# A change to a kernel

A Trainium2 kernel in raw Bass. Each change is traced through the code before it is run; then its result is given, and at the end why.

## The inputs

From the reference program:

~~~python
D_MODEL = 1024
BATCH = 1
SEQ = 256
DEPTH = 2
CHUNK = 64
SSM_WIDTH = D_MODEL // 4
SSM_GROUP = 16
SSM_GROUPS = SSM_WIDTH // SSM_GROUP
SSM_STATE = 64
GMLP_WIDTH = D_MODEL // 4
GMLP_HEADS = 4
GMLP_HEAD_DIM = GMLP_WIDTH // GMLP_HEADS
GMLP_WINDOW = 128
DIFF_WIDTH = D_MODEL // 2
DIFF_HEADS = 4
DIFF_VDIM = DIFF_WIDTH // DIFF_HEADS
DIFF_QK_DIM = DIFF_VDIM // 2
MIX_WIDTH = SSM_WIDTH + GMLP_WIDTH + DIFF_WIDTH
IN_COLS = SSM_WIDTH + 2 * GMLP_WIDTH + 3 * DIFF_WIDTH
D_FF = ((8 * D_MODEL // 3 + 127) // 128) * 128
CONV_WIDTH = 3
ROPE_THETA = 10000.0
Q_BLOCK = 128
EPS = 1e-6
DEPTH_2 = 1
HEAD_DIM = 64
BRANCH_WIDTH = D_MODEL // 2
A_GROUPS = ((128, 1), (512, 4), (2048, 16))
A_HEADS = BRANCH_WIDTH // HEAD_DIM
B_HEADS = BRANCH_WIDTH // HEAD_DIM
B_KV_HEADS = B_HEADS // 4
M_HEADS = 4
M_HEAD_DIM = BRANCH_WIDTH // M_HEADS
N_MEM = 256
GRID_W = 64
NORM_EPS = 1e-6
NEG_INF = -1e30
N_BRANCHES = 3
A_QKV = 3 * len(A_GROUPS) * A_HEADS * HEAD_DIM
def setup_inputs(seed=0):
    out = dict(first_inputs(seed))
    for name, value in second_inputs(seed + 1).items():
        if name != "x":
            out[name + "_2"] = value
    return out
def setup_inputs(seed=0):
    import zlib
    import numpy as np
    out = dict(_drawn_inputs(seed))
    spreads = {}
    factors = {'ssm_a_re': 64.0,
     'ssm_a_im': 22.256,
     'ssm_log_dt': 25.032,
     'ssm_b_re': 30.064,
     'ssm_b_im': 31.32,
     'ssm_c_re': 30.632,
     'ssm_c_im': 32.224,
     'ssm_b_glu': 46.296,
     'gmlp_v_g': 5.421,
     'gmlp_b_s': 4.666,
     'q_norm_g': 4.05,
     'k_norm_g': 4.53,
     'lambda_k1': 8.0,
     'subln_g': 3.681,
     'ffn_norm_g': 2.832,
     'b_merge_2': 14.395,
     'q_norm_2': 40.289,
     'k_norm_2': 58.074,
     'g_mem_2': 22.798,
     'conv_b': 2.998,
     'g_pre_2': 3.488,
     'w_br_a_2': 8.0,
     'g_post_2': 8.0}
    for name, (base, spread) in spreads.items():
        noise = np.random.default_rng([zlib.crc32(name.encode()), seed]).standard_normal(out[name].shape)
        drawn = base * np.exp(spread * noise) if base else spread * noise
        out[name] = __import__('jax').numpy.asarray(drawn.astype(out[name].dtype))
    for name, factor in factors.items():
        out[name] = (out[name] * factor).astype(out[name].dtype)
    return out
~~~

## The kernel

This version passes the check below. Parts that the changes do not touch are left out, as marked.

~~~python
from contextlib import ExitStack
import math
import numpy as np
import concourse.bass as bass
from concourse import mybir
P = 128
TOK, TT = 256, 2
D, KD = 1024, 8
LAYERS = 2
GROUPS, GCH, STATE = 16, 16, 64
ST = GROUPS * STATE // P
QKD, VD, DH = 64, 128, 4
# ... lines 13 to 24 left out
for _l in range(LAYERS):
    CHUNKS += [(f"ssm_u{_l}", 8, 256), (f"q{_l}", 8, 512), (f"k{_l}", 8, 512), (f"v{_l}", 8, 512),
               (f"gmlp{_l}", 8, 512), (f"out{_l}_0", 8, 512), (f"out{_l}_1", 8, 512)]
# ... lines 28 to 37 left out
def chunk(name):
    return NAMES.index(name)
def end_pair(name):
    c = chunk(name)
    return FIRST[c] + PAIRS[c]
# ... lines 43 to 47 left out
for _l in range(LAYERS):
# ... lines 49 to 52 left out
    EMPTIED[f"gmlp{_l}"] = [("vn_ready", 2 * _l + 2), ("ug_ready", 2 * _l + 2)]
# ... lines 54 to 83 left out
def build(nc, weights, x, mem, cols, rows, lams, bmerge, consts, amask, bexp, cexp, wst, wglu, out, upto=99):
    with ExitStack() as ctx:
# ... lines 86 to 88 left out
        def sem(name):
            if name not in sems:
                sems[name] = ctx.enter_context(nc.semaphore(name))
            return sems[name]
# ... lines 93 to 111 left out
        hss = sbt(ctx, "hss", [P, 16])
        hr = sbt(ctx, "hr", [P, 2, 16])
# ... lines 114 to 137 left out
        ropeq = sbt(one, "ropeq", [P, 4, TT, QKD])
# ... lines 139 to 157 left out
        hsq = sbt(mix, "hsq", [P, TT, 512])
# ... lines 159 to 314 left out
        def post_rotate(eng, l, s, products):
            mine = [x for x in range(ST) if (x in POOL_POST) == (s in POOL_POST)]
            name = "state_ready_pool" if s in POOL_POST else "state_ready"
            before = len(mine) * l + mine.index(s)
# ... lines 319 to 336 left out
        def _(pe):
# ... lines 338 to 360 left out
            def project(name, fm=False, xh=xth, xl=xtl, ready=None, pairs=None):
                c = chunk(name)
                _, n_k, cw = CHUNKS[c]
                banks = [PJ[BUF[c]][:, 0, :], PJ[BUF[c]][:, 1, :]]
                before = [i for i in range(c) if BUF[i] == BUF[c]]
                per = 1024 // cw
                for j in (range(PAIRS[c]) if pairs is None else pairs):
                    if j == 0 and before:
                        for s, n in EMPTIED[NAMES[before[-1]]]:
                            pe.wait_ge(sem(s), n)
                    if ready:
                        pe.wait_ge(ready[0], ready[1] + (j + 1) * ready[2])
                    m = pair_products(FIRST[c] + j, j * per, banks, fm, xh, xl, cw, n_k - 1)
                    m.then_inc(pair_used, 1)
# ... lines 375 to 379 left out
                if n >= 2:
                    aux_free_before_norm(n)
                for t in range(TT):
                    pe.wait_ge(sem("xn_ready"), 2 * n + t + 1)
                    for f in range(KD):
                        o = AUX[f // 2][:, (f % 2) * TOK + t * P:(f % 2) * TOK + (t + 1) * P]
                        m = pe.transpose(o, xn[:, t, f * P:(f + 1) * P], ident)
                        if t == 1 and f % 2 == 1:
                            m.then_inc(sem("xt_tr"), 1)
            def aux_free_before_norm(n):
                if n in (2, 4):
                    l = n // 2 - 1
                    pe.wait_ge(sem("mix_lo"), 4 * (l + 1))
            norm_transposes(0)
            project("km", fm=True, ready=(sem("xt_lo"), 0, 2))
            project("vm")
            norm_transposes(1)
            for l in range(LAYERS):
                if l > 0:
                    norm_transposes(1 + 2 * l)
                xt = (sem("xt_lo"), 8 * (1 + 2 * l), 4)
                project(f"ssm_u{l}", fm=True, ready=xt)
                pe.wait_ge(sem("bex_landed"), 16 * (l + 1))
                pe.wait_ge(sem("u_ready"), l + 1)
                pe.wait_ge(sem("xt_lo"), 8 * (2 + 2 * l))
                for s in range(ST):
                    if s >= 4:
                        pe.wait_ge(sem("bu_ready"), ST * l + s - 3)
                    q = slice(32 * (s % 4), 32 * (s % 4) + 32)
                    for c in range(2):
                        m = pe.matmul(AUX[s % 4][:, c * TOK:(c + 1) * TOK], bex[q, c, s // 4, :], uT[q, s // 4, :],
                                      start=(c == 0), stop=True, skip_group_check=True)
                    m.then_inc(sem("bu_done"), 1)
                project(f"q{l}")
                project(f"k{l}")
                def head_transposes(which, banks, n):
                    pe.wait_ge(sem("bu_ready"), ST * (l + 1))
                    pe.wait_ge(sem("rope_ready"), 4 * (2 * l + which + 1))
                    for h in range(DH):
                        for t in range(TT):
                            o = banks[h // 2][:, (h % 2) * TOK + t * P:(h % 2) * TOK + (t + 1) * P]
                            m = pe.transpose(o, xn[:, t, which * 512 + h * P:which * 512 + (h + 1) * P], ident)
                    m.then_inc(sem("qk_tr"), 1)
# ... lines 423 to 429 stand in the diff
                    if b == 2:
                        pe.wait_ge(sem("da_exp"), 16 * l + EXPS[0])
                    for c, bank in enumerate(DBANKS[b]):
                        pe.matmul(bank[:, :], identb[:, :], maskb[:, t, :], start=True, stop=False, skip_group_check=True)
                    for i, h in enumerate(heads):
                        for c, bank in enumerate(DBANKS[b]):
                            m = pe.matmul(bank[:, i * n:(i + 1) * n], qT[c * QKD:(c + 1) * QKD, h, t * P:(t + 1) * P],
                                          kT[c * QKD:(c + 1) * QKD, h, 0:n], start=False, stop=True, skip_group_check=True)
                    m.then_inc(sem("da_sc"), 1)
                def prob_transposes(b):
                    pe.wait_ge(sem("da_w"), 3 * l + b + 1)
                    if b == 2:
                        pe.wait_ge(sem("da_pt"), 3 * l + 1)
                    for i in range(4):
                        m = pe.transpose(PJ[buf(f"v{l}")][:, b % 2, i * P:(i + 1) * P], sm[:, b % 2, 1, i * P:(i + 1) * P], ident)
                    m.then_inc(sem("da_tr"), 1)
                def values(b):
                    t, heads = DB[b]
                    pe.wait_ge(sem("da_pt"), 3 * l + b + 1)
                    for i, h in enumerate(heads):
                        for k in range(t + 1):
                            m = pe.matmul(PJ[buf(f"gmlp{l}")][:, t, h * VD:(h + 1) * VD], pT[:, b % 2, i * (t + 1) + k, :],
                                          v_sb[:, k, h * VD:(h + 1) * VD], start=(k == 0), stop=(k == t), skip_group_check=True)
                    m.then_inc(sem("da_pv"), 1)
                pe.wait_ge(sem("qk_ev"), 4 * (l + 1))
                pe.wait_ge(sem("v_ready"), 2 * (l + 1))
                if l == 0:
# ... lines 457 to 463 stand in the diff
                    pe.wait_ge(sem(s), n)
                values(0)
                prob_transposes(1)
                values(1)
                prob_transposes(2)
                values(2)
                pe.wait_ge(sem("vn_ready"), 2 * (l + 1))
                pe.wait_ge(sem("wst_ready"), l + 1)
                pe.wait_ge(sem("da_exp"), 16 * (l + 1))
                for h in range(4):
                    m = pe.matmul(T0[:, h * P:(h + 1) * P], wsts[:, h, :], md_vn(h), start=(h == 0), stop=True,
                                  skip_group_check=True)
                m.then_inc(sem("sgu_done"), 1)
                pe.wait_ge(sem("cex_ready"), 2 * (l + 1))
                for ct in range(2):
                    for j in range(4):
                        s = 4 * ct + j
                        mine = [x for x in range(ST) if (x in POOL_POST) == (s in POOL_POST)]
                        pe.wait_ge(sem("state_ready_pool" if s in POOL_POST else "state_ready"), 2 * (len(mine) * l + mine.index(s) + 1))
                        for c in range(2):
                            m = pe.matmul(T1[32 * j:32 * j + 32, ct * TOK:(ct + 1) * TOK], cex[:, c, s, :], bu[:, s, c, :],
                                          start=(c == 0), stop=(c == 1), skip_group_check=True)
                m.then_inc(sem("y_done"), 1)
                pe.wait_ge(sem("sgu_ready"), 4 * (l + 1))
                for f in range(2):
                    for t in range(TT):
                        m = pe.transpose(S0[:, f * TOK + t * P:f * TOK + (t + 1) * P], xn[:, t, 512 + f * P:512 + (f + 1) * P], ident)
                m.then_inc(sem("mix_tr"), 1)
                pe.wait_ge(sem("diff_ready"), 2 * (l + 1))
                for f in range(4):
                    for t in range(TT):
                        bank = (S1, T0)[f // 2]
                        m = pe.transpose(bank[:, (f % 2) * TOK + t * P:(f % 2) * TOK + (t + 1) * P],
                                         xn[:, t, f * P:(f + 1) * P], ident)
                m.then_inc(sem("mix_tr"), 1)
                pe.wait_ge(sem("wglu_landed"), 16 * (l + 1))
                pe.wait_ge(sem("gelu_ready"), 2 * (l + 1))
                pe.wait_ge(sem("mix_lo"), 4 * l + 1)
                for f in range(2):
                    for k in range(2):
                        m = pe.matmul(S0[:, f * TOK:(f + 1) * TOK], wglus[:, k, f * P:(f + 1) * P], md_g(k),
                                      start=(f == 0 and k == 0), stop=(k == 1), skip_group_check=True)
                m.then_inc(sem("glu_done"), 1)
                pe.wait_ge(sem("mix_lo"), 4 * (l + 1))
                project(f"out{l}_0")
                project(f"out{l}_1")
                norm_transposes(2 + 2 * l)
                xt = (sem("xt_lo"), 8 * (2 + 2 * l), 2)
                for j in range(UNITS):
                    project(f"up{l}_{j}", fm=True, ready=xt)
                for i in range(2):
                    project(f"down{l}_{i}", xh=hth, xl=htl, ready=None if i else (sem("ht_lo"), UNITS * l, 1))
# ... lines 516 to 518 left out
            project("mq", fm=True, ready=(sem("xt_lo"), 40, 2))
            project("bq")
            project("bkv")
            project("gb")
# ... lines 523 to 533 left out
            project("gm")
# ... lines 535 to 563 left out
            for c, nm in enumerate(A_CHUNKS):
                for j in range(4):
                    project(nm, pairs=[j])
# ... lines 567 to 612 left out
            for n in range(24):
                project(f"mg{n // 4}", pairs=[n % 4])
# ... lines 615 to 638 left out
            for nm in BRANCH_ORDER:
                b = "bma".index(nm[0])
                project("br" + nm, xh=oth[:, 4 * b:4 * b + 4, :], xl=otl[:, 4 * b:4 * b + 4, :],
# ... lines 642 to 651 left out
            project("wo0", ready=(sem("m_lo"), 0, 1))
            project("wo1")
        @block.scalar
        def _(act):
            at = [0]
            def hi_upto(n):
                while at[0] < min(n, stop_pair):
                    p = at[0]
                    act.wait_ge(raw_landed[p % RAW], 16 * (p // RAW + 1))
                    if p >= RING:
                        act.wait_ge(pair_used, p - RING + 1)
                    act.activation(whi[:, p % RING, :], raw[:, p % RAW, :], ACT.Copy).then_inc(hi_ready, 1)
                    at[0] += 1
# ... lines 665 to 673 left out
                g, o = NORM_GAIN[n]
                for f in range(KD):
                    if f % 2 == 0:
                        act.wait_ge(sem("xt_tr"), 4 * n + f // 2 + 1)
                    act.activation(xth[:, f, :], AUX[f // 2][:, (f % 2) * TOK:(f % 2 + 1) * TOK], ACT.Copy,
                                   scale=col(g, o + f, 1)).then_inc(sem("xt_hi"), 1)
            for t in range(TT):
                act.wait_ge(sem(f"mem_landed{t}"), 16)
                for half in range(2):
                    squares(0, xn, t, half)
            hi_upto(2)
            act.wait_ge(sem("x_landed"), 16)
            for t in range(TT):
                for half in range(2):
                    squares(1, xres, t, half)
            act.wait_ge(sem("col_landed"), 16)
            norm_hi(0)
            act.activation(sp_[:, 0, :], col("ldt"), ACT.Exp).then_inc(sem("par_a"), 1)
            hi_upto(end_pair("km") - 2)
            act.wait_ge(sem("par_d"), 1)
            act.activation(sp_[:, 3, :], sp_[:, 1, :], ACT.Exp).then_inc(sem("par_a"), 1)
            act.activation(lamv[:, 2:4], lamv[:, 0:2], ACT.Exp).then_inc(sem("par_a"), 1)
            act.activation(lamv[:, 6:8], lamv[:, 4:6], ACT.Exp).then_inc(sem("par_a"), 1)
            act.activation(sp_[:, 6, :], sp_[:, 5, :], ACT.Sin).then_inc(sem("par_a"), 1)
            act.activation(sp_[:, 7, :], sp_[:, 5, :], ACT.Sin, scale=0.5).then_inc(sem("par_a"), 1)
            hi_upto(end_pair("km") + 1)
            for t in range(TT):
                act.wait_ge(pair_used, end_pair("km"))
                act.copy(kmT[:, 2 * t:2 * t + 2, :], PJ[0][:, t, :]).then_inc(sem("mem_ev"), 1)
            hi_upto(end_pair("vm") + 1)
            for t in range(TT):
                act.wait_ge(pair_used, end_pair("vm"))
                act.copy(vm[:, t, :], PJ[1][:, t, :]).then_inc(sem("mem_ev"), 1)
            for l in range(LAYERS):
                act.wait_ge(pair_used, FIRST[chunk(f"ssm_u{l}")])
                norm_hi(1 + 2 * l)
                hi_upto(end_pair(f"ssm_u{l}") + 2)
                if l == 0:
                    act.wait_ge(sem("par_d"), 1)
                for s in range(ST):
                    act.wait_ge(sem("bu_done"), ST * l + s + 1)
                    act.copy(bu[:, s, :, :], AUX[s % 4][:, :]).then_inc(sem("bu_ready"), 1)
                    if s % 2:
# ... lines 717 to 735 stand in the diff
                    m.then_inc(sem("v_ready"), 1)
                act.wait_ge(sem("qk_tr"), 2 * l + 2)
                act.copy(kT[:, 0:2, :], T0[:, :]).then_inc(sem("qk_ev"), 1)
                act.copy(kT[:, 2:4, :], T1[:, :]).then_inc(sem("qk_ev"), 1)
                c = chunk(f"gmlp{l}")
                hi_upto(end_pair(f"gmlp{l}") + 2)
                act.wait_ge(pair_used, FIRST[c] + PAIRS[c])
                act.wait_ge(sem("ssq_ready"), n_sq[0])
                for t in range(TT):
                    if t:
                        act.wait_ge(sem("gss_ready"), 2 * l + 1)
                    act.activation(sqs[:, 0:256], PJ[BUF[c]][:, t, 256:512], ACT.Square,
                                   accum_out=gss[:, l, t:t + 1]).then_inc(sem("gss_ready"), 1)
                def exps(b):
                    t, heads = DB[b]
                    n = P * (t + 1)
                    act.wait_ge(sem("da_nb"), 3 * l + b + 1)
                    if b == 2:
                        act.wait_ge(sem("da_tr"), 3 * l + 1)
                    for c, bank in enumerate(DBANKS[b]):
                        for i in range(len(heads)):
                            act.activation(sm[:, b % 2, c, i * n:(i + 1) * n], bank[:, i * n:(i + 1) * n], ACT.Exp,
                                           bias=st_[:, b, 2 + c, i:i + 1], scale=QKD ** -0.5,
                                           accum_out=st_[:, b, 4 + c, i:i + 1]).then_inc(sem("da_exp"), 1)
                def prob_evac(b):
                    act.wait_ge(sem("da_tr"), 3 * l + b + 1)
                    if b == 2:
                        act.wait_ge(sem("da_pv"), 3 * l + 1)
                    act.copy(pT[:, b % 2, :, :], PJ[buf(f"v{l}")][:, b % 2, :]).then_inc(sem("da_pt"), 1)
                exps(0)
                hi_upto(end_pair(f"gmlp{l}") + 3)
                exps(1)
                hi_upto(end_pair(f"gmlp{l}") + 4)
                prob_evac(0)
                exps(2)
                prob_evac(1)
                prob_evac(2)
                hi_upto(end_pair(f"gmlp{l}") + RING)
                for t in range(TT):
                    act.wait_ge(sem("da_o"), 2 * l + t + 1)
                    act.activation(hsq[:, t, :], xn[:, t, 0:512], ACT.Square).then_inc(sem("osq_ready"), 1)
                act.wait_ge(sem("ypre_ready"), 2 * (l + 1))
# ... lines 778 to 780 left out
                act.wait_ge(pair_used, end_pair(f"gmlp{l}"))
# ... lines 782 to 791 left out
                for i in range(2):
                    nm = f"out{l}_{i}"
                    hi_upto(end_pair(nm) + (1 if i == 0 else RING))
# ... lines 795 to 814 left out
                for j in range(UNITS + 1):
                    if j < UNITS:
                        hi_upto(end_pair(f"up{l}_{j}") + 3)
                        unit_first(j)
                        hi_upto(end_pair(f"up{l}_{j}") + 4)
                    if j > 0:
                        unit_hi(j - 1)
                        if j < UNITS:
                            hi_upto(end_pair(f"up{l}_{j}") + 5)
                    if j < UNITS:
                        unit_gelu(j)
                for i in range(2):
                    nm = f"down{l}_{i}"
                    hi_upto(end_pair(nm) + (1 if i == 0 else RING))
# ... lines 829 to 837 left out
            hi_upto(end_pair("mq") + 1)
# ... lines 839 to 841 left out
            hi_upto(end_pair("bq") + 1)
# ... lines 843 to 845 left out
            hi_upto(end_pair("bkv") + 1)
# ... lines 847 to 850 left out
            def gate_tanh(nm, th):
                i = SILU_ORDER.index(nm)
# ... lines 853 to 857 left out
            hi_upto(end_pair("gb") + 2)
# ... lines 859 to 865 left out
            hi_upto(end_pair("gm") + 2)
            gate_tanh("gm", sm2)
            for c, nm in enumerate(A_CHUNKS):
                for j in range(4):
                    n = 4 * c + j
                    hi_upto(F2 + n + 3)
# ... lines 872 to 897 left out
            hi_upto(F3 + 2)
            act.wait_ge(sem("a_tr"), 12)
            gate_tanh("ga", rt)
            for n in range(24):
                hi_upto(F3 + n + 3)
                for k in a_slots(n):
                    if k < AH * TT:
                        act.wait_ge(sem("a_nb"), k + 1)
                        act.activation(sm2[:, k % 2, :], sm2[:, k % 2, :], ACT.Exp, bias=sx[:, k % 4, 1:2], scale=HD ** -0.5,
                                       accum_out=sx[:, k % 4, 2:3]).then_inc(sem("a_exp"), 1)
                    if 1 <= k <= AH * TT:
                        act.wait_ge(sem("a_ptr"), k)
                        if k >= 3:
                            act.wait_ge(sem("apv_done"), k - 2)
                        act.copy(pT2[:, (k - 1) % 2, 0:4, :], T0[:, :]).then_inc(sem("a_pt"), 1)
                        act.copy(pT2[:, (k - 1) % 2, 4:6, :], T1[:, 0:TOK]).then_inc(sem("a_pt"), 1)
                if n % 4 == 1 and n > 4:
                    merge_tanh(act, n // 4 - 1)
            merge_tanh(act, 5)
            hi_upto(F3 + 24 + RING)
            for i in range(6):
                act.wait_ge(sem("o_tr"), i + 1)
                act.activation(oth[:, 2 * i:2 * i + 2, :], OBANKS[i % 4][:, :], ACT.Copy, scale=0.5).then_inc(sem("o_hi"), 1)
            hi_upto(FIRST[chunk("wo0")] + 3)
            for i in range(4):
                act.wait_ge(sem("m_tr"), i + 1)
                act.activation(xth[:, 2 * i:2 * i + 2, :], AUX[i][:, :], ACT.Copy, scale=0.5).then_inc(sem("m_hi"), 1)
            for i in range(2):
                nm = f"wo{i}"
                hi_upto(end_pair(nm) + 1)
                act.wait_ge(pair_used, end_pair(nm))
                for t in range(TT):
                    act.wait_ge(sem("ssq_ready"), n_sq[0])
                    n_sq[0] += 1
                    act.activation(sqs[:, :], PJ[buf(nm)][:, t, :], ACT.Square,
                                   accum_out=ssq[:, 6, 2 * t + i:2 * t + i + 1]).then_inc(sem("ssq_ready"), 1)
        @block.gpsimd
        def _(pool):
            pool.memset(mhalf[:], -0.5).then_inc(sem("mhalf_ready"), 1)
            pool.wait_ge(sem("mhalf_ready"), 1)
            steps = [0]
            def link(ins):
                steps[0] += 1
                ins.then_inc(sem("pool_chain"), 1)
                pool.wait_ge(sem("pool_chain"), steps[0])
            def power(out_, in_, n, width, signal):
                link(pool.tensor_scalar(out_, in_, 1.0 / width, EPS, ALU.mult, ALU.add))
                pool.tensor_tensor(out_, out_, mhalf[:, 0:n], ALU.pow).then_inc(sem(signal), 1)
            def norm_rstd(n):
# ... lines 947 to 952 stand in the diff
                    pool.wait_ge(sem("pre_rot"), 2 * (ST * l + s))
                if l and s == 0:
                    pool.wait_ge(sem("state_ready_pool"), 2 * len(POOL_POST) * l)
                cc, ss = wide(tab[:, 0, s, :], 2), wide(tab[:, 1, s, :], 2)
                pool.tensor_tensor(mp[:, 0, :, :], bu[:, s, :, :], cc, ALU.mult).then_inc(sem("pool_chain"), 1)
                pool.tensor_tensor(mp[:, 1, :, :], bu[:, s, :, :], ss, ALU.mult).then_inc(sem("pool_chain"), 1)
                steps[0] += 2
                pool.wait_ge(sem("pool_chain"), steps[0])
                pool.tensor_tensor(bu[:, s, 0, :], mp[:, 0, 0, :], mp[:, 1, 1, :], ALU.add).then_inc(sem("pre_rot"), 1)
                pool.tensor_tensor(bu[:, s, 1, :], mp[:, 0, 1, :], mp[:, 1, 0, :], ALU.subtract).then_inc(sem("pre_rot"), 1)
            norm_rstd(0)
            norm_rstd(1)
            pool.wait_ge(sem("par_done"), 1)
            fold_coefficient(pool, link, 0, v_sb[:, :, :].rearrange("p t (o a b) -> p (t o) a b", o=2, b=32))
            table_base(pool, link, 0)
            table_factor(pool, link, tb)
            table_factor(pool, link, ta)
            for s in range(0, ST, 2):
                table_product(pool, link, 0, s, v_sb[:, :, :].rearrange("p k (c a b) -> p k c a b", c=2, a=16))
            for l in range(LAYERS):
                if l > 0:
# ... lines 974 to 982 stand in the diff
                for s in POOL_POST:
                    pool.wait_ge(sem("scanned"), 2 * (ST * l + s + 1))
                    pool.wait_ge(sem("pre_rot"), 2 * ST * (l + 1))
                    post_rotate(pool, l, s, mp)
                pool.wait_ge(sem("oss_ready"), l + 1)
                power(hr[:, 0, 0:8], hss[:, 0:8], 8, VD, "or_ready")
                norm_rstd(2 + 2 * l)
                for j in range(UNITS):
                    pool.wait_ge(sem("ffn_gelu"), UNITS * l + j + 1)
                    if j >= 2 or l:
                        pool.wait_ge(sem("ht_lo"), UNITS * l + j - 1)
                    pool.tensor_tensor(gtd[:, j % 2, :, :], acc[:, j % 2, 0:2, :], acc[:, j % 2, 2:4, :],
                                       ALU.mult).then_inc(sem("gated"), 1)
                    if l + 1 < LAYERS:
                        if j == 1:
                            table_base(pool, link, l + 1)
                            table_factor(pool, link, tb)
                        if j == 2:
                            table_factor(pool, link, ta)
                        if 3 <= j < 3 + ST // 2:
                            table_product(pool, link, l + 1, 2 * (j - 3),
                                          xn[:, 0, :].rearrange("p (k c a b) -> p k c a b", k=2, c=2, a=16))
                        if j == 3 + ST // 2:
                            fold_coefficient(pool, link, l + 1, xn[:, 0, :].rearrange("p (o a b) -> p o a b", o=4, b=32))
            if upto == 1:
                return
            norm_rstd(5)
            pool.wait_ge(sem("bhss_ready"), 1)
            power(hr[:, 0, 0:16], hss[:, 0:16], 16, HD, "bhr_ready")
            pool.wait_ge(sem("bhss_ready"), 2)
            power(hr[:, 1, 0:4], hss[:, 0:4], 4, HD, "bhr_ready")
            for c in range(6):
                if c:
                    pool.wait_ge(sem("a_tr"), 2 * c)
                else:
                    pool.wait_ge(sem("b_tr"), 1)
                for t in range(TT):
                    pool.wait_ge(sem("rot_terms"), 4 * c + 2 * t + 2)
                    c8, s8 = (xn[:, t, i * 512:(i + 1) * 512].rearrange("p (g d) -> p g d", g=8) for i in range(2))
                    o8 = rt[:, t, :].rearrange("p (g d) -> p g d", g=8)
                    pool.tensor_tensor(o8[:, :, 0:32], c8[:, :, 0:32], s8[:, :, 32:64], ALU.subtract).then_inc(sem("a_rope"), 1)
                    pool.tensor_tensor(o8[:, :, 32:64], c8[:, :, 32:64], s8[:, :, 0:32], ALU.add).then_inc(sem("a_rope"), 1)
            for i in range(6):
# ... lines 1026 to 1028 left out
                for t in range(TT):
                    pool.wait_ge(sem("y_gated"), 2 * i + t + 1)
                    m = merged[:, t, 512 * n:512 * n + 512]
                    at = ("abm".index(b)) * D + 512 * n
# ... lines 1033 to 1037 left out
        def _(dve):
# ... lines 1039 to 1043 left out
                ins.then_inc(sem("dve_chain"), 1)
                dve.wait_ge(sem("dve_chain"), steps[0])
            def lo_upto(n):
                while at[0] < min(n, stop_pair):
                    p = at[0]
                    dve.wait_ge(hi_ready, p + 1)
                    dve.tensor_tensor(wlo[:, p % RING, :], raw[:, p % RAW, :], whi[:, p % RING, :].bitcast(F32),
                                      ALU.subtract).then_inc(lo_ready, 1)
                    at[0] += 1
# ... lines 1053 to 1064 left out
            lo_upto(2)
# ... lines 1066 to 1090 left out
            lo_upto(end_pair("km") - 3)
# ... lines 1092 to 1102 left out
            dve.wait_ge(sem("par_a"), 6)
            for l in range(LAYERS):
                link(dve.tensor_tensor(nlam[:, l:l + 1], lamv[:, 6 + l:7 + l], lamv[:, 2 + l:3 + l], ALU.subtract))
                link(dve.tensor_scalar(nlam[:, l:l + 1], nlam[:, l:l + 1], -LAMBDA_INIT[l], None, ALU.add))
            are, aim = col("are"), col("aim")
            link(dve.tensor_tensor(v[13], v[7], v[7], ALU.mult))
            link(dve.tensor_scalar(v[8], v[13], -2.0, 1.0, ALU.mult, ALU.add))
            link(dve.tensor_tensor(v[14], v[3], v[8], ALU.mult))
            link(dve.tensor_tensor(v[15], v[3], v[6], ALU.mult))
            link(dve.tensor_scalar(v[14], v[14], -1.0, None, ALU.add))
            link(dve.tensor_tensor(v[16], are, are, ALU.mult))
            link(dve.tensor_tensor(v[17], aim, aim, ALU.mult))
            link(dve.tensor_tensor(v[16], v[16], v[17], ALU.add))
            link(dve.reciprocal(v[16], v[16]))
            link(dve.tensor_tensor(v[17], v[14], are, ALU.mult))
            link(dve.tensor_tensor(v[18], v[15], aim, ALU.mult))
            link(dve.tensor_tensor(v[17], v[17], v[18], ALU.add))
            link(dve.tensor_tensor(v[9], v[17], v[16], ALU.mult))
            link(dve.tensor_tensor(v[17], v[15], are, ALU.mult))
            link(dve.tensor_tensor(v[18], v[14], aim, ALU.mult))
            link(dve.tensor_tensor(v[17], v[17], v[18], ALU.subtract))
            link(dve.tensor_tensor(v[10], v[17], v[16], ALU.mult))
            link(dve.tensor_scalar(v[11], v[10], -1.0, None, ALU.mult))
            link(dve.tensor_scalar(v[12], v[9], -1.0, None, ALU.mult))
            dve.sem_inc(sem("par_done"), 1)
            lo_upto(end_pair("km") + 1)
            lo_upto(end_pair("vm") - 2)
            for l in range(LAYERS):
                for i, (g, tb_) in enumerate((("qg", cosv), ("qg", sinv), ("kg", cosv), ("kg", sinv))):
                    link(dve.tensor_tensor(ropeq[:, i, :, :], tb_, wide(row(g, 64 * l, 64), TT), ALU.mult))
                dve.wait_ge(sem("wst_landed"), 16 * (l + 1))
                dve.memset(wsts[64:128, :, 0:64], 0.0).then_inc(sem("wst_ready"), 1)
                dve.wait_ge(sem("xt_tr"), 4 * (1 + 2 * l))
                dve.wait_ge(sem("cex_ready"), 2 * (l + 1))
                norm_scale(1 + 2 * l, xres)
                if l == 0:
                    lo_upto(end_pair("vm") + 1)
                norm_lo(1 + 2 * l)
                lo_upto(end_pair(f"ssm_u{l}") + 1)
                c = chunk(f"ssm_u{l}")
                dve.wait_ge(pair_used, FIRST[c] + PAIRS[c])
                dve.tensor_copy(uT[:, :, :], PJ[BUF[c]][:, 0, :]).then_inc(sem("u_ready"), 1)
                lo_upto(end_pair(f"ssm_u{l}") + 3)
# ... lines 1146 to 1152 stand in the diff
                    for t in range(TT):
                        m = dve.tensor_reduce(hss[:, 8 * t:8 * t + 8], hsq[:, t, :].rearrange("p (g d) -> p g d", g=8), AX.X, ALU.add)
                        if t == 0:
                            steps[0] += 1
# ... lines 1157 to 1163 stand in the diff
                        dve.tensor_tensor(qn[:, t, :].rearrange("p (g d) -> p g d", g=8), g8,
                                          wide(hr[:, i, 8 * t:8 * t + 8], QKD, 2), ALU.mult).then_inc(sem("qn_ready"), 1)
                    dve.wait_ge(sem("qn_ready"), 2 * (2 * l + i + 1))
                    for t in range(TT):
                        q8 = qn[:, t, :].rearrange("p (g d) -> p g d", g=8)
                        t2 = hsq[:, t, :].rearrange("p (g d) -> p g d", g=8)
                        o8 = xn[:, t, 512 * i:512 * i + 512].rearrange("p (g d) -> p g d", g=8)
                        cg, sg = (wide(ropeq[:, 2 * i + j, t, :], 8) for j in range(2))
                        dve.tensor_tensor(t2, q8, sg, ALU.mult).then_inc(sem("dve_chain"), 1)
                        dve.tensor_tensor(q8, q8, cg, ALU.mult).then_inc(sem("dve_chain"), 1)
                        steps[0] += 2
                        dve.wait_ge(sem("dve_chain"), steps[0])
                        dve.tensor_tensor(o8[:, :, 0:32], q8[:, :, 0:32], t2[:, :, 32:64], ALU.subtract).then_inc(sem("rope_ready"), 1)
                        dve.tensor_tensor(o8[:, :, 32:64], q8[:, :, 32:64], t2[:, :, 0:32], ALU.add).then_inc(sem("rope_ready"), 1)
                def ssm_scan(s):
                    dve.wait_ge(sem("pre_rot"), 2 * (ST * l + s + 1))
                    r = sp_[:, 3, 8 * l + s:8 * l + s + 1].to_broadcast([P, TOK])
                    for c in range(2):
                        dve.tensor_tensor_scan(bu[:, s, c, :], r, bu[:, s, c, :], 0.0, ALU.mult, ALU.add).then_inc(sem("scanned"), 1)
                    if s in POOL_POST:
                        return
                    dve.wait_ge(sem("scanned"), 2 * (ST * l + s + 1))
                    post_rotate(dve, l, s, md[:, 1:3, :, :])
                def batch_max(b):
                    t, heads = DB[b]
                    k = len(heads)
                    dve.wait_ge(sem("da_sc"), 3 * l + b + 1)
                    for c, bank in enumerate(DBANKS[b]):
                        link(dve.tensor_reduce(st_[:, b, c, 0:k], bank[:, :].rearrange("p (h n) -> p h n", h=k), AX.X, ALU.max))
                    dve.tensor_scalar(st_[:, b, 2:4, 0:k], st_[:, b, 0:2, 0:k], -(QKD ** -0.5), None, ALU.mult).then_inc(sem("da_nb"), 1)
                def combine(b):
                    k = len(DB[b][1])
                    dve.wait_ge(sem("da_exp"), 16 * l + EXPS[b])
                    link(dve.reciprocal(st_[:, b, 6:8, 0:k], st_[:, b, 4:6, 0:k]))
                    link(dve.scalar_tensor_tensor(out=st_[:, b, 7, 0:k], in0=st_[:, b, 7, 0:k], scalar=nlam[:, l:l + 1],
                                                  in1=st_[:, b, 4, 0:k], op0=ALU.mult, op1=ALU.mult))
                    p1 = sm[:, b % 2, 1, :].rearrange("p (h n) -> p h n", h=k)
                    link(dve.tensor_tensor(p1, p1, wide(st_[:, b, 7, 0:k], 512 // k, 2), ALU.mult))
                    dve.tensor_tensor(sm[:, b % 2, 1, :], sm[:, b % 2, 1, :], sm[:, b % 2, 0, :], ALU.add).then_inc(sem("da_w"), 1)
                def out_scale(t):
                    dve.wait_ge(sem("da_pv"), 3 * l + (1 if t == 0 else 3))
                    for b in ((0,) if t == 0 else (1, 2)):
                        k = len(DB[b][1])
                        a = DB[b][1][0] * VD
                        o = xn[:, t, a:a + k * VD].rearrange("p (h n) -> p h n", h=k)
                        i = PJ[buf(f"gmlp{l}")][:, t, a:a + k * VD].rearrange("p (h n) -> p h n", h=k)
                        m = dve.tensor_tensor(o, i, wide(st_[:, b, 6, 0:k], VD, 2), ALU.mult)
                        if b == 1:
# ... lines 1212 to 1221 stand in the diff
                ssm_scan(3)
                lo_upto(end_pair(f"gmlp{l}"))
                batch_max(0)
                batch_max(1)
                ssm_scan(4)
                combine(0)
                c = chunk(f"gmlp{l}")
                dve.wait_ge(sem("gr_ready"), l + 1)
                dve.wait_ge(sem("qk_tr"), 2 * (l + 1))
                for t in range(TT):
                    dve.scalar_tensor_tensor(out=xn[:, t, 768:1024], in0=PJ[BUF[c]][:, t, 256:512], scalar=gr[:, l, t:t + 1],
                                             in1=row("vg", 256 * l, 256), op0=ALU.mult, op1=ALU.mult).then_inc(sem("vn_ready"), 1)
                    dve.tensor_copy(ug[:, t, :], PJ[BUF[c]][:, t, 0:256]).then_inc(sem("ug_ready"), 1)
                ssm_scan(5)
                combine(1)
                batch_max(2)
                out_scale(0)
                combine(2)
                ssm_scan(6)
                out_scale(1)
                ssm_scan(7)
                lo_upto(end_pair(f"gmlp{l}") + RING)
                dve.wait_ge(sem("sgu_done"), l + 1)
                for h in range(4):
                    dve.scalar_tensor_tensor(out=xn[:, :, 512 + h * 64:576 + h * 64],
                                             in0=T0[:, h * P:(h + 1) * P].rearrange("p (t d) -> p t d", t=TT),
                                             scalar=col("bs", 4 * l + h, 1), in1=ug[:, :, h * 64:(h + 1) * 64],
                                             op0=ALU.add, op1=ALU.mult).then_inc(sem("sgu_ready"), 1)
                dve.wait_ge(sem("y_done"), l + 1)
                for f in range(2):
                    dve.scalar_tensor_tensor(out=md[:, 1, f, :], in0=uT[:, f, :], scalar=col("dskip", 2 * l + f, 1),
                                             in1=T1[:, f * TOK:(f + 1) * TOK], op0=ALU.mult, op1=ALU.add).then_inc(sem("ypre_ready"), 1)
                dve.wait_ge(sem("osq_ready"), 2 * (l + 1))
                dve.wait_ge(sem("hr_ready"), 2 * (l + 1))
                dve.tensor_reduce(hss[:, 0:8], hsq[:, :, :].rearrange("p t (g d) -> p (t g) d", g=4), AX.X, ALU.add)\
                   .then_inc(sem("oss_ready"), 1)
                dve.wait_ge(sem("mix_tr"), 2 * l + 1)
                dve.wait_ge(sem("mix_hi"), 4 * l + 1)
                dve.tensor_tensor(xtl[:, 2:4, :], S0[:, :].rearrange("p (f d) -> p f d", f=2), xth[:, 2:4, :].bitcast(F32),
                                  ALU.subtract).then_inc(sem("mix_lo"), 1)
                dve.wait_ge(sem("or_ready"), l + 1)
                a8 = xn[:, :, 0:512]
                for t in range(TT):
                    a4 = xn[:, t, 0:512].rearrange("p (g d) -> p g d", g=4)
                    link(dve.tensor_tensor(a4, a4, wide(hr[:, 0, 4 * t:4 * t + 4], VD, 2), ALU.mult))
# ... lines 1267 to 1277 left out
                def residual(nm, i, ahead):
                    c = chunk(nm)
                    lo_upto(end_pair(nm) + ahead)
# ... lines 1281 to 1307 left out
                for j in range(UNITS + 1):
                    if j < UNITS:
                        lo_upto(end_pair(f"up{l}_{j}") + 3)
                        unit_taps(j)
                        lo_upto(end_pair(f"up{l}_{j}") + 4)
# ... lines 1313 to 1320 left out
            lo_upto(end_pair("mq") + 1)
# ... lines 1322 to 1324 left out
            lo_upto(end_pair("bq") + 1)
            def head_norm_rope(heads, squares_, source, sq_sem, n_sq, which, temp, outs, sems_):
                w = heads * HD
                dve.wait_ge(sem(sq_sem), n_sq)
                for t in range(TT):
                    m = dve.tensor_reduce(hss[:, heads * t:heads * t + heads], squares_(t).rearrange("p (g d) -> p g d", g=heads),
# ... lines 1331 to 1336 left out
                for t in range(TT):
                    g8 = source(t).rearrange("p (g d) -> p g d", g=heads)
                    x8 = temp(t, 0).rearrange("p (g d) -> p g d", g=heads)
                    dve.tensor_tensor(x8, g8, wide(hr[:, which, heads * t:heads * t + heads], HD, 2), ALU.mult).then_inc(sem(sems_[0]), 1)
# ... lines 1341 to 1356 left out
            lo_upto(end_pair("bkv") + 1)
# ... lines 1358 to 1368 left out
            def silu(nm, th):
                i = SILU_ORDER.index(nm)
# ... lines 1371 to 1374 left out
            lo_upto(end_pair("gb") + 2)
            silu("gb", sm2)
            lo_upto(end_pair("gm") + 2)
# ... lines 1378 to 1390 left out
            for c, nm in enumerate(A_CHUNKS):
                for j in range(4):
                    n = 4 * c + j
                    lo_upto(F2 + n + 3)
                    if j == 0 and 1 <= c <= 6:
                        rot_terms(c - 1)
                    for k in bm_slots(n):
# ... lines 1398 to 1408 left out
                        if k >= 2:
# ... lines 1410 to 1412 left out
                            o = gat[:, "bm".index(br), t, h * w:(h + 1) * w]
# ... lines 1414 to 1417 left out
            lo_upto(F3 + 2)
            silu("ga", rt)
            dve.wait_ge(sem("ma_landed"), 16)
            for n in range(24):
                lo_upto(F3 + n + 3)
# ... lines 1423 to 1452 left out
            lo_upto(F3 + 24 + RING)
# ... lines 1454 to 1458 left out
            for i, b in enumerate(BRANCH_ORDER):
                nm = "br" + b
                n = int(b[1])
                lo_upto(min(end_pair(nm) + 2, FIRST[chunk("wo0")] + 3))
                dve.wait_ge(pair_used, end_pair(nm))
                dve.wait_ge(sem("gate_ready"), 6)
                at_ = "abm".index(b[0]) * D + 512 * n
# ... lines 1466 to 1475 left out
            for i in range(2):
                nm = f"wo{i}"
                lo_upto(end_pair(nm) + 1)
# ... lines 1479 to 1513 left out
def layout(i):
# ... lines 1515 to 1517 left out
    for l in range(LAYERS):
        w = i["w_in"][l]
        at = 0
        for nm, n in (("ssm_u", 256), ("gmlp", 512), ("q", 512), ("k", 512), ("v", 512)):
# ... lines 1522 to 1531 left out
    for nm, n in [(f"a{c}{g}", 512) for c in "qkv" for g in range(NG)] + \
# ... lines 1533 to 1541 left out
    for (nm, k, n), first, pairs in zip(CHUNKS, FIRST, PAIRS):
        per = 1024 // n
        weights[first:first + pairs] = tiles[nm].reshape(pairs, per, P, n).transpose(0, 2, 1, 3).reshape(pairs, P, 1024)
# ... lines 1545 to 1590 left out
~~~

## The check

Each version is built for the chip and then run in the instruction-level simulator with its race detector on. The run must end, and the outputs must be finite and agree with the reference within bounds. A version can fail by a data race, a semaphore race, a deadlock, NaN or inf, wrong values, a read of memory that it has not written, or a refusal by the build. The simulator fills memory that was never written with NaN and refuses most reads of bytes that still belong to an earlier tile.

## Change 1, to the kernel above

~~~diff
--- before.py
+++ after.py
@@ -423,7 +423,7 @@
                 head_transposes(0, (S0, S1), 0)
                 project(f"v{l}")
                 head_transposes(1, (T0, T1), 1)
-                project(f"gmlp{l}", pairs=[0])
+                project(f"gmlp{l}", pairs=[0, 1])
                 def scores(b):
                     t, heads = DB[b]
                     n = P * (t + 1)
@@ -457,7 +457,7 @@
                     pe.wait_ge(sem("maskb_ready"), 3)
                 scores(0)
                 scores(1)
-                project(f"gmlp{l}", pairs=[1, 2, 3])
+                project(f"gmlp{l}", pairs=[2, 3])
                 scores(2)
                 prob_transposes(0)
                 for s, n in EMPTIED[f"gmlp{l}"]:
@@ -717,19 +717,19 @@
                         hi_upto(end_pair(f"ssm_u{l}") + 3 + s // 2)
                 for i, nm in enumerate("qk"):
                     c = chunk(f"{nm}{l}")
-                    hi_upto(end_pair(f"{nm}{l}") + 1)
+                    hi_upto(end_pair(f"{nm}{l}") + 4)
                     act.wait_ge(pair_used, FIRST[c] + PAIRS[c])
                     for t in range(TT):
                         if t == 0 and (i or l):
                             act.wait_ge(sem("hss_ready"), 2 * l + i)
                         act.activation(hsq[:, t, :], PJ[BUF[c]][:, t, :], ACT.Square).then_inc(sem("hsq_ready"), 1)
                     if i == 1:
-                        hi_upto(end_pair(f"k{l}") + 3)
+                        hi_upto(end_pair(f"k{l}") + 5)
                         act.wait_ge(sem("qk_tr"), 2 * l + 1)
                         act.copy(qT[:, 0:2, :], S0[:, :]).then_inc(sem("qk_ev"), 1)
                         act.copy(qT[:, 2:4, :], S1[:, :]).then_inc(sem("qk_ev"), 1)
                 c = chunk(f"v{l}")
-                hi_upto(end_pair(f"v{l}") + 2)
+                hi_upto(end_pair(f"v{l}") + 4)
                 act.wait_ge(pair_used, FIRST[c] + PAIRS[c])
                 for t in range(TT):
                     m = act.copy(v_sb[:, t, :], PJ[BUF[c]][:, t, :])
@@ -947,6 +947,7 @@
                 pool.wait_ge(sem("ssq_ready"), 4 * (n + 1))
                 link(pool.tensor_tensor(ssm1[:, n, :], ssq[:, n, 0:4:2], ssq[:, n, 1:4:2], ALU.add))
                 power(rstd[:, n, :], ssm1[:, n, :], 2, D, "rstd_ready")
+            HR_AFTER = ((0, 3), (3, 5))
             def pre_rotate(l, s):
                 pool.wait_ge(sem("bu_ready"), ST * l + s + 1)
                 if ST * l + s:
@@ -974,9 +975,9 @@
                     norm_rstd(1 + 2 * l)
                 for s in range(ST):
                     pre_rotate(l, s)
-                    if s in (3, 5):
-                        pool.wait_ge(sem("hss_ready"), 2 * l + s // 2)
-                        power(hr[:, s // 5, 0:16], hss[:, :], 16, QKD, "hr_ready")
+                    if s in HR_AFTER[l]:
+                        pool.wait_ge(sem("hss_ready"), 2 * l + 1 + HR_AFTER[l].index(s))
+                        power(hr[:, HR_AFTER[l].index(s), 0:16], hss[:, :], 16, QKD, "hr_ready")
                     if s == 7:
                         pool.wait_ge(sem("gss_ready"), 2 * (l + 1))
                         power(gr[:, l, :], gss[:, l, :], 2, 256, "gr_ready")
@@ -1146,7 +1147,7 @@
                 def qk_norm_rope(i, nm):
                     c = chunk(f"{nm}{l}")
                     pj = PJ[BUF[c]]
-                    lo_upto(end_pair(f"{nm}{l}") + 1)
+                    lo_upto(end_pair(f"{nm}{l}") + 3)
                     dve.wait_ge(sem("hsq_ready"), 4 * l + 2 * i + 2)
                     if i or l:
                         dve.wait_ge(sem("hr_ready"), 2 * l + i)
@@ -1157,7 +1158,7 @@
                             m.then_inc(sem("dve_chain"), 1)
                             dve.wait_ge(sem("dve_chain"), steps[0])
                     m.then_inc(sem("hss_ready"), 1)
-                    lo_upto(end_pair(f"{nm}{l}") + 2)
+                    lo_upto(end_pair(f"{nm}{l}") + 5)
                     dve.wait_ge(sem("hr_ready"), 2 * l + i + 1)
                     for t in range(TT):
                         g8 = pj[:, t, :].rearrange("p (g d) -> p g d", g=8)
@@ -1212,10 +1213,10 @@
                             link(m)
                     m.then_inc(sem("da_o"), 1)
                 qk_norm_rope(0, "q")
-                lo_upto(end_pair(f"q{l}") + 3)
+                lo_upto(end_pair(f"q{l}") + 6)
                 ssm_scan(0)
                 qk_norm_rope(1, "k")
-                lo_upto(end_pair(f"k{l}") + 3)
+                lo_upto(end_pair(f"k{l}") + 6)
                 ssm_scan(1)
                 ssm_scan(2)
                 lo_upto(end_pair(f"v{l}") + 3)
~~~

### Trace

1. Hunks in order.
 - PE: gmlp pairs 0,1 now precede `scores(0)`, and pairs 2,3 follow `scores(1)`. This touches `PJ[buf(gmlp)]` and `pair_used`.
 - ACT: `hi_upto` targets become q+4, k+4, k+5 and v+4 (`whi`, `raw`, `hi_ready`).
 - Pool: `HR_AFTER` places the `hr` power after s=0 and s=3 in layer 0, and after s=3 and s=5 in layer 1.
 - DVE: `lo_upto` inside `qk_norm_rope` becomes +3 before the square sums and +5 after them. After each rope it becomes +6 (`wlo`, `lo_ready`).

2. Numbers. The pair count is 8·cw/1024. ssm_u has 2 pairs and q, k, v, gmlp have 4 each. With E = `end_pair(ssm_u)`, the ends are q E+4, k E+8, v E+12, gmlp E+16.

3. Pool indices. In layer 0, s=0 gives a wait for `hss_ready` 1 and slot `hr[:,0]`. s=3 gives a wait for 2 and slot 1. In layer 1, s=3 gives 3 and s=5 gives 4, equal to the old 2·1+1 and 2·1+2. Slot indices 0 and 1 also match the old `s // 5`. DVE waits for `hr_ready` 2l+i+1, which matches.

4. Could Pool, stopped after s=0, block the DVE that feeds it? `hss_ready` 1 needs `hsq_ready` 2 from ACT. ACT reaches that after its `bu` copies, which need only PE and AUX banks. The DVE has no `pre_rot` wait before the first `hss_ready`. At s=3 Pool waits for 2. DVE reaches it after `ssm_scan(0)`, whose printed wait on Pool is `pre_rot` 2, already met by s=0. No cycle there.

5. Lower bounds on the hidden constants RING and RAW. In the passing code ACT runs `hi_upto(end_pair(gmlp)+4)` before `prob_evac(0)`. DVE has by then run only `lo_upto(end_pair(gmlp))`. Its next cast, `lo_upto(... + RING)`, sits behind `out_scale(1)`, which needs `prob_evac(2)`. So hi reaches E+20 with lo at E+16. A raw slot cannot be reloaded before its low part is taken, so RAW ≥ 4. PE's out projection waits for `mix_lo`, so `pair_used` is at most E+16, and `act.wait_ge(pair_used, p - RING + 1)` gives RING ≥ 4.

6. Cast lookahead, as a deadlock question. ACT's q phase asks hi E+8, needing at most `pair_used` E+4. DVE gives lo E+7 before waiting for `hsq_ready`, so q can finish.
 ACT's k phase asks hi E+12, needing at most used E+8. DVE gives lo E+9 before its `hr_ready` wait, and the matching hi E+9 comes from that ACT phase.
 Then ACT asks hi E+13, needing at most used E+9. PE gets there through `head_transposes(0)`, which needs q's rope and not ACT. DVE's lo E+13 matches exactly.
 In the v phase hi E+16 needs at most used E+12, and lo E+13 is enough for v. The casts form no cycle.

7. gmlp split. Pair 1 needs lo E+14, which DVE supplies by `lo_upto(end_pair(k)+6)` before `batch_max(0)`. The order of pairs is the same, so `pair_used` values keep their meaning. Its banks are the PJ pair, while scores write `DBANKS`, whose assignment is not printed. Pair 0 was already resident there across scores, so the accumulation was open across the same instructions.

8. Buffers shared by ACT and DVE around the moved casts: `hsq`. ACT writes `hsq[:, t, :]` with squares for q, then for k. DVE reduces it, signals `hss_ready`, and in the rope uses `t2 = hsq[:, t, :]`. It writes q8·sg there and reads it again for both halves of `o8`. What keeps ACT's k squares from overwriting `t2` of q's rope?

9. ACT's waits before the k squares are `hi_upto(...)`, `pair_used` ≥ E+8 and `hss_ready` ≥ 2l+1. The last is signalled after the reduction and before the rope, so it protects the reduction only.

10. Was `pair_used` E+8 the guard before? The old DVE ran lo up to E+5, the reduction, lo up to E+6, then the rope, then `lo_upto(end_pair(q)+3)` = E+7, then E+9 in k's phase. Pair E+7 (count E+8) of k had its low part made only after q's rope on the DVE's FIFO queue. The body of `pair_products` is not printed, but the low part is an operand of the product and `lo_ready` exists for it. So k could not finish until the rope was behind the DVE, and the squares came after.

11. New order: lo up to E+7, reduction, `hss_ready`, lo up to E+9, wait `hr_ready`, qn, rope. All of k's low parts (count E+8) now exist before the rope. PE runs `project(k)` right after `project(q)`; `head_transposes(0)` with its `rope_ready` wait comes later. Thus `pair_used` E+8 can be met with no rope instruction issued.

12. Does ACT's new hi target E+12 restore the order? Its last pair needs `pair_used` ≥ E+12−RING, at most E+8, met before the rope. It needs raw slot reuse with lo at least E+12−RAW, at most E+8, also met by E+9. Neither depends on the rope. Could k's PJ buffer wait do it? The `BUF` and `EMPTIED` lines for it are unseen. km and vm use PJ 0 and 1, and alternation would make k wait for ssm_u's `u_ready`. Even a `qn_ready` wait would precede the `t2` writes.

13. Therefore ACT's `Square` into `hsq[:, 0, :]` for k and DVE's `t2` write and reads for q have no ordering path. The engines are independent, and the Trainium skill's overview calls unsynced concurrent access to one memory a real hazard. Both layers have this gap. Damage could be a wrong rotated q or a wrong k square sum.

14. The k rope's `t2` is met by no later ACT `hsq` write before `osq_ready`, which follows `da_o`, well after that rope. That place closes.

15. Weighing: Pool's reordered powers, the cast targets and the gmlp split all close. The `hsq` ordering, formerly carried by the late low casts of k, is gone in layer 0 already. The forecast is a data race on `hsq` between ACT and DVE, reported ahead of any value comparison. The residual doubt is the unprinted buffer and product waits.

Verdict before the run: it fails with a data race (chance of passing: 8 in 100).

### Result

The version failed with a data race.

~~~text
RaceCondition: Single-core race (core 0)
WRITE(hsq) without proper synchronization with prior op WRITE(hsq) which is Activation instruction #67, but this WRITE is only synchronized with Activation instructions through #63.
Prior Instruction I-7532 : ACT Activation wait:S[hss_ready]>=1 out=[dt.float32@hsq_set:[[1024, 128], [1, 512]]] in=[dt.float32@PJ0_set:[[1024, 128], [1, 512]], 0, 1, 0] func=ActivationFunctionType.Square  update:S[hsq_ready]++1
Current Instruction I-10163 : DVE TensorTensor wait:S[qn_ready]>=2 out=[dt.float32@hsq_set:[[1024, 128], [1, 512]]] in=[dt.float32@qn_set:[[1024, 128], [1, 512]], dt.float32@ropeq_set+128:[[512, 128], [0, 8], [1, 64]]] op=AluOpType.mult  update:S[dve_chain]++1
~~~

## Trying a fix

Step 15, resting on steps 8 to 12, names this fault. I-7532 is ACT's k square into `hsq` for layer 0, after `hss_ready` 1. I-10163 is q's rope write at `qn_ready` 2, synchronized only through Activation #63, not #67. ACT must wait for q's rope.

~~~diff
--- before.py
+++ after.py
@@ -723,4 +723,5 @@
                         if t == 0 and (i or l):
                             act.wait_ge(sem("hss_ready"), 2 * l + i)
+                            act.wait_ge(sem("rope_ready"), 4 * (2 * l + i))
                         act.activation(hsq[:, t, :], PJ[BUF[c]][:, t, :], ACT.Square).then_inc(sem("hsq_ready"), 1)
                     if i == 1:
~~~

Each rope adds 4 to `rope_ready`, after its `hsq` reads, so counts 4, 8 and 12 cover each reuse by the q and k squares in both layers. The new risk is a deadlock. Before the k wait ACT has cast through k's end plus 4, beyond the DVE's q target of q's end plus 5, and Pool needs only finished `bu` copies. No cycle is visible. A second race in unprinted buffer waits or behind the gmlp split remains possible. Chance of passing: 85 in 100.

The patched version passed the check.

The patched version passed, so the `hsq` race is gone and no other fault showed in either layer; it was not run on a chip. The patch cures the fault and gives up the overlap of k's squares, and of the ACT work queued behind them, with q's rope. The forecast's "Pool needs only finished `bu` copies" is false: `power` also waits for `hss_ready`, which the DVE signals before that rope, so no cycle follows.

## Why change 1 failed

The deciding rule is that conflicting accesses by independent engines must be ordered by waits, directly or through other engines; it comes from the message and the Trainium skill's architecture page. Before the change k's last low cast, behind q's rope, was an accidental guard, given that a product waits for its low part (`pair_products` is not printed). A chip could be harmed, depending on timing; the resulting values were not run.

The trace in hindsight. The trace's forecast was right. Steps 8 to 11 decided it, and the message confirms the pair.

Step 4, "need only PE and AUX banks", is false: the `bu` copies are interleaved with `hi_upto(end_pair(f"ssm_u{l}") + 3 + s // 2)`, reaching E+6, so cast resources are also needed.

Step 6, "needs q's rope and not ACT", is false: `head_transposes` also waits for `bu_ready` ≥ 8(l+1), which ACT increments. ACT has already issued those copies, so no cycle follows.

Steps 5, 6, 10 and 12 rested on unprinted raw reload, product or buffer waits. The result settles the doubt in 12: no hidden wait ordered the pair. The patched version's pass shows no fault in the cast, Pool and gmlp reorderings taken together, in the simulator; no run tested them one by one.

To carry over. When work such as these casts is moved earlier on one engine, check which buffer reuse was ordered only because that work came late and held back another engine. A wait on the reduction does not cover a later reuse of the same buffer as a temporary.
